# A change to a kernel

A Trainium2 kernel in Tile. Each change is traced through the code before it is run; then its result is given, and at the end why.

## The inputs

From the reference program:

~~~python
D_MODEL = 1024
BATCH = 1
SEQ = 512
DEPTH = 2
CHUNK = 64
PLE_DIM = 256
D_POOL = D_MODEL // 2
D_CONV = D_MODEL - D_POOL
POOL_WINDOWS = (2, 4, 8, 16)
POOL_GROUP = D_POOL // len(POOL_WINDOWS)
CONV_KERNEL = 31
HEAD_DIM = 64
N_HEADS = D_MODEL // HEAD_DIM
LEFT_CHUNKS = 8
BAND = (LEFT_CHUNKS + 1) * CHUNK
MAX_REL_DIST = 256
D_FF = ((8 * D_MODEL // 3) + 127) // 128 * 128
FFN_CONV_KERNEL = 3
N_EVEN = (DEPTH + 1) // 2
N_ODD = DEPTH // 2
DEEPNORM_ALPHA = (2 * DEPTH) ** 0.25
DEEPNORM_BETA = (8 * DEPTH) ** -0.25
LN_EPS = 1e-5
NEG_INF = -1e30
kernel_name = "hybrid_pool_conv_chunkattn_encoder"
_drawn_inputs = setup_inputs
def setup_inputs(seed: int = 0) -> dict:
    key = jax.random.key(seed)
    ks = jax.random.split(key, 32)
    f32 = jnp.float32
    def nrm(k, shape, scale):
        return jax.random.normal(k, shape, f32) * scale
    d_in_even = D_POOL + 2 * D_CONV
    return {
        "x": nrm(ks[0], (BATCH, SEQ, D_MODEL), 1.0),
        "p": nrm(ks[1], (DEPTH, BATCH, SEQ, PLE_DIM), 1.0),
        "mix_w_in": nrm(ks[2], (N_EVEN, D_MODEL, d_in_even), D_MODEL ** -0.5),
        "pool_w": nrm(ks[3], (N_EVEN, len(POOL_WINDOWS), POOL_GROUP, POOL_GROUP), POOL_GROUP ** -0.5),
        "pool_scale": 1.0 + nrm(ks[4], (N_EVEN, D_POOL), 0.1),
        "conv_dw_w": nrm(ks[5], (N_EVEN, CONV_KERNEL, D_CONV), CONV_KERNEL ** -0.5),
        "conv_dw_b": nrm(ks[6], (N_EVEN, D_CONV), 0.02),
        "conv_ln_g": 1.0 + nrm(ks[7], (N_EVEN, D_CONV), 0.02),
        "conv_ln_b": nrm(ks[8], (N_EVEN, D_CONV), 0.02),
        "mix_w_out": nrm(ks[9], (N_EVEN, D_MODEL, D_MODEL), D_MODEL ** -0.5 * DEEPNORM_BETA),
        "attn_w_qkv": nrm(ks[10], (N_ODD, D_MODEL, 3 * D_MODEL), D_MODEL ** -0.5),
        "attn_rel_bias": nrm(ks[11], (N_ODD, N_HEADS, 2 * MAX_REL_DIST + 1), 0.5),
        "attn_w_o": nrm(ks[12], (N_ODD, D_MODEL, D_MODEL), D_MODEL ** -0.5 * DEEPNORM_BETA),
        "ln_mix_g": 1.0 + nrm(ks[13], (DEPTH, D_MODEL), 0.02),
        "ln_mix_b": nrm(ks[14], (DEPTH, D_MODEL), 0.02),
        "ffn_w_up": nrm(ks[15], (DEPTH, D_MODEL, 2 * D_FF), D_MODEL ** -0.5),
        "ffn_dw_w": nrm(ks[16], (DEPTH, FFN_CONV_KERNEL, D_FF), FFN_CONV_KERNEL ** -0.5),
        "ffn_dw_b": nrm(ks[17], (DEPTH, D_FF), 0.02),
        "ffn_w_down": nrm(ks[18], (DEPTH, D_FF, D_MODEL), D_FF ** -0.5 * DEEPNORM_BETA),
        "ple_w_proj": nrm(ks[19], (DEPTH, PLE_DIM, D_MODEL), PLE_DIM ** -0.5),
        "ple_w_gate": nrm(ks[20], (DEPTH, D_MODEL, D_MODEL), D_MODEL ** -0.5),
        "ple_b_gate": nrm(ks[21], (DEPTH, D_MODEL), 0.02),
        "ln_ffn_g": 1.0 + nrm(ks[22], (DEPTH, D_MODEL), 0.02),
        "ln_ffn_b": nrm(ks[23], (DEPTH, D_MODEL), 0.02),
    }
def setup_inputs(seed=0):
    import zlib
    import numpy as np
    out = dict(_drawn_inputs(seed))
    spreads = {}
    factors = {'pool_scale': 2.896,
     'conv_dw_b': 8.0,
     'conv_ln_g': 8.0,
     'conv_ln_b': 8.0,
     'attn_rel_bias': 2.87,
     'ffn_dw_b': 8.0,
     'ple_b_gate': 8.0}
    for name, (base, spread) in spreads.items():
        noise = np.random.default_rng([zlib.crc32(name.encode()), seed]).standard_normal(out[name].shape)
        drawn = base * np.exp(spread * noise) if base else spread * noise
        out[name] = __import__('jax').numpy.asarray(drawn.astype(out[name].dtype))
    for name, factor in factors.items():
        out[name] = (out[name] * factor).astype(out[name].dtype)
    return out
~~~

## The kernel

This version passes the check below. Parts that the changes do not touch are left out, as marked.

~~~python
from collections import deque
from itertools import chain
import concourse.bass as bass
import concourse.tile as tile
from concourse import mybir
from concourse.masks import make_identity
from concourse._compat import with_exitstack
F32 = mybir.dt.float32
F32R = mybir.dt.float32r
AF = mybir.ActivationFunctionType
ALU = mybir.AluOpType
PSUM = bass.MemoryType.PSUM
P = 128
S = 512
D = 1024
KD = D // P
NT = S // P
DFF = 2816
KF = DFF // P
HD = 64
NH = 16
NP = NH // 2
TAPS = 31
PAD = TAPS - 1
POOL_WINDOWS = (2, 4, 8, 16)
CHUNKS = (6, 8, 8)
NB = 7
NRAW = 3
TICK = (6, 4)
LAG = 2
WARM = 2
NOSYNC = mybir.DependencyInfo(mybir.DependencyClass.NoSync, mybir.DependencyReason.DATA)
ALPHA = 4.0 ** 0.25
EPS = 1e-5
NEG = -1e30
C_DW = 0
C_DWB = C_DW + 4 * TAPS
C_CG = C_DWB + 4
C_CB = C_CG + 4
C_PS = C_CB + 4
C_FW = C_PS + 4
C_FB = C_FW + 2 * KF * 3
C_RC = C_FB + 2 * KF
C_N = C_RC + 16 * len(POOL_WINDOWS)
@with_exitstack
def trunk(ctx, tc, x, xt, pt, cols, w_in, w_pool, w_mo, w_qk, w_v, w_o, relb, rows, w_up, w_dn, w_pp, w_pg, out):
    nc = tc.nc
    vec, act, pool, pe = nc.vector, nc.scalar, nc.gpsimd, nc.tensor
    const = ctx.enter_context(tc.tile_pool(name="const", bufs=1))
    bcp = ctx.enter_context(tc.tile_pool(name="bcp", bufs=1))
    big = ctx.enter_context(tc.tile_pool(name="big", bufs=1))
    wp = ctx.enter_context(tc.tile_pool(name="wp", bufs=NB))
    sm = ctx.enter_context(tc.tile_pool(name="sm", bufs=2))
    psp = ctx.enter_context(tc.tile_pool(name="psp", bufs=4, space=PSUM))
    def psa():
        return psp.tile([P, 512], F32, tag="a", name="psa")
    def psb():
        return psp.tile([P, 512], F32, tag="b", name="psb")
    def split_into(hi, lo, src, eng=vec):
        act.copy(hi, src)
        eng.tensor_tensor(lo, src, hi.bitcast(F32), op=ALU.subtract)
    def mm3(o, ah, al, bh, bl, first, last):
        pe.matmul(o, lhsT=ah, rhs=bh, start=first, stop=False)
        pe.matmul(o, lhsT=ah, rhs=bl, start=False, stop=False)
        pe.matmul(o, lhsT=al, rhs=bh, start=False, stop=last)
    mark = [0]
    def pin(engines):
        ins = nc.cur_bb.bb.instructions
        for eng in engines:
            prev = None
            for i in ins[mark[0] :]:
                if i.engine == eng.engine:
                    if prev is not None:
                        tc.add_manual_dep(i, prev.name, NOSYNC, reason="written order")
                    prev = i
        mark[0] = len(ins)
    order = [w_in[u] for u in range(8)] + [w_pp[0], w_pp[1], w_pool] + [w_mo[u] for u in range(8)]
    order += [w_pg[u] for u in range(8)]
    def ffn_order(i):
        f0 = 0
        for nk in CHUNKS:
            order.extend(w_up[i][u] for u in range(2 * f0, 2 * (f0 + nk)))
            for h in range(2):
                u0 = h * (KF // 2) + f0 // 2
                order.extend(w_dn[i][u] for u in range(u0, u0 + nk // 2))
            f0 += nk
    ffn_order(0)
    order += [w_v[u] for u in range(8)] + [w_qk[u] for u in range(2 * NP)] + [w_o[u] for u in range(8)]
    for h in range(2):
        order += [w_pg[8 + 4 * h + u] for u in range(4)] + [w_pp[2 + h]]
    ffn_order(1)
    class Weights:
        def __init__(self):
            self.raw, self.parts = [], []
            self.taken = self.freed = 0
            self.lag, self.auto, self.eng = 0, True, vec
        def piece(self, n, cuts):
            ap = order[n]
            if n == len(self.raw):
                self.raw.append((wp.tile([P, 1024], F32, tag="wraw", name="wraw", bufs=NRAW), ap.shape[-1]))
            c = slice((0, *cuts)[-2], min(cuts[-1], ap.shape[-1]))
            nc.sync.dma_start(self.raw[n][0][:, c], ap[:, c])
        def load(self, n):
            while len(self.raw) < min(n, len(order)):
                self.piece(len(self.raw), (1024,))
        def split(self, cuts=None):
            raw, n = self.raw[len(self.parts)]
            hi = wp.tile([P, 1024], F32R, tag="whi", name="whi")
            lo = wp.tile([P, 1024], F32R, tag="wlo", name="wlo")
            self.parts.append((hi, lo))
            c0 = 0
            for c1 in cuts or (n,):
                split_into(hi[:, c0:c1], lo[:, c0:c1], raw[:, c0:c1], self.eng)
                c0 = c1
                if cuts:
                    yield
        def pump(self, most=NB):
            n = min(len(order), self.freed + NB - self.lag, len(self.parts) + most)
            while len(self.parts) < n:
                self.load(len(self.parts) + NRAW)
                for _ in self.split():
                    pass
            self.load(len(self.parts) + NRAW)
        def take(self):
            self.taken += 1
            while len(self.parts) < self.taken:
                self.pump_one()
            return self.parts[self.taken - 1]
        def pump_one(self):
            assert len(self.parts) < self.freed + NB
            self.load(len(self.parts) + NRAW)
            for _ in self.split():
                pass
        def free(self):
            self.freed += 1
            if self.auto:
                self.pump()
    W = Weights()
    def fm_gen(o, a):
        hi, lo = W.take()
        for k in range(KD):
            c = slice(k * P, k * P + P)
            mm3(o, hi[:, c], lo[:, c], a[0][:, k, :], a[1][:, k, :], k == 0, k == KD - 1)
            if k == KD // 2 - 1:
                yield
        W.free()
    def fm_tile(a):
        o = psa()
        for _ in fm_gen(o, a):
            pass
        return o
    def tm_mm(o, t, unit, kk, a, k0, first, last):
        ts = slice(t * P, (t + 1) * P)
        c = slice(kk * 512, (kk + 1) * 512)
        ah, al = a(k0 + kk)
        mm3(o, ah[:, ts], al[:, ts], unit[0][:, c], unit[1][:, c], first, last)
    def of(pair):
        return lambda k: (pair[0][:, k, :], pair[1][:, k, :])
    def tm_units(o, a, ks, nk):
        unit = None
        for k in ks:
            if k % 2 == 0:
                unit = W.take()
            for t in range(NT):
                tm_mm(o[t], t, unit, k % 2, a, k - k % 2, k == 0, k == nk - 1)
            if k % 2:
                W.free()
            yield
    def tm_first(o, a, nk):
        unit = W.take()
        for t in range(NT):
            for k in range(2):
                tm_mm(o[t], t, unit, k, a, 0, k == 0, k == nk - 1)
            if t == NT - 1:
                W.free()
            if t % 2:
                yield
    def run(gen):
        for _ in gen:
            pass
    class ByToken:
        def __init__(self, a, nk, alloc):
            self.a, self.nk, self.alloc = a, nk, alloc
            self.units, self.o, self.done = None, {}, [0] * NT
        def rest(self, t):
            self.mm(t, range(self.done[t], self.nk))
        def mm(self, t, ks=None):
            if self.units is None:
                self.units = [W.take() for _ in range(self.nk // 2)]
            if t not in self.o:
                self.o[t] = self.alloc()
            for k in range(self.nk) if ks is None else ks:
                self.done[t] = k + 1
                tm_mm(self.o[t], t, self.units[k // 2], k % 2, self.a, k - k % 2, k == 0, k == self.nk - 1)
                if t == NT - 1 and k % 2:
                    W.free()
    def pipeline(acc, pre, tr, mm, ev):
        W.eng = pool
        acc(0)
        acc(1)
        pre(0)
        acc(2)
        pre(1)
        tr(0)
        W.auto = False
        acc(3)
        W.pump(2)
        pre(2)
        W.auto = True
        W.pump()
        tr(1)
        mm(0)
# ... lines 213 to 220 left out
        W.eng = vec
        mm(3)
        ev(3)
    ident = const.tile([P, P], F32, name="ident")
    cst = const.tile([P, C_N], F32, name="cst")
    eps_t = const.tile([P, 1], F32, name="eps_t")
    nhalf = const.tile([P, 1], F32, name="nhalf")
    def col(i):
        return cst[:, i : i + 1]
    r = [const.tile([P, D], F32, name=f"r{t}") for t in range(NT)]
    A0 = (big.tile([P, 8, 512], F32R, name="a0h"), big.tile([P, 8, 512], F32R, name="a0l"))
    wa = big.tile([P, 4, D], F32, tag="a1h", name="wa")
    A1 = [None, big.tile([P, 8, 512], F32R, name="a1l")]
    def bcast_row(i, tag):
        t = bcp.tile([P, D], F32, tag=tag, name=tag)
        nc.sync.dma_start(t, rows[i : i + 1, :].broadcast_to([P, D]))
        return t
    H = (slice(0, 512), slice(512, 1024))
    class Norm:
        def __init__(self, row):
            self.g, self.b = bcast_row(row, "g"), bcast_row(row + 1, "b")
            self.st = [sm.tile([P, 2, 6], F32, tag="st", name="st", bufs=4) for _ in range(NT)]
        def stats(self, t, h):
            vec.bn_stats(self.st[t][:, h, :], r[t][:, H[h]])
        def moments(self, t):
            mv = sm.tile([P, 2], F32, tag="mv", name="mv")
            vec.bn_aggr(mv, self.st[t])
            ve = sm.tile([P, 1], F32, tag="ve", name="ve")
            vec.tensor_scalar(ve, mv[:, 1:2], EPS, None, op0=ALU.add)
            rs = sm.tile([P, 1], F32, tag="rs", name="rs")
            pool.tensor_tensor(rs, ve, nhalf, op=ALU.pow)
            return mv, rs
        def apply(self, t, mv, rs, h):
            c = H[h]
            vec.scalar_tensor_tensor(r[t][:, c], r[t][:, c], mv[:, 0:1], self.g[:, c], op0=ALU.subtract, op1=ALU.mult)
            vec.scalar_tensor_tensor(r[t][:, c], r[t][:, c], rs[:, 0:1], self.b[:, c], op0=ALU.mult, op1=ALU.add)
        def whole(self, t):
            mv, rs = self.moments(t)
            for h in range(2):
                self.apply(t, mv, rs, h)
    def transposed(t, dst):
        for h in range(2):
            p = psa()
            for f in range(4):
                pe.transpose(p[:, f * P : (f + 1) * P], r[t][:, h * 512 + f * P : h * 512 + (f + 1) * P], ident)
            dh = dst[0][:, 4 * h : 4 * h + 4, t * P : (t + 1) * P]
            dl = dst[1][:, 4 * h : 4 * h + 4, t * P : (t + 1) * P]
            split_into(dh, dl, p.rearrange("p (f c) -> p f c", f=4))
    def residual(t, h, o, scale):
        c = H[h]
        if scale:
            vec.scalar_tensor_tensor(r[t][:, c], r[t][:, c], ALPHA, o, op0=ALU.mult, op1=ALU.add)
        else:
            vec.tensor_tensor(r[t][:, c], r[t][:, c], o, op=ALU.add)
    class Gate:
        def __init__(self, h, bg, mp, tag, pp=None, pth=None):
            self.tag = tag
            self.h, self.bg, self.mp, self.pp, self.pth = h, bg, mp, pp, pth
            self.by = ByToken(of(A0), KD, psa)
            self.q, self.u = {}, None
        def mm(self, t):
            self.by.mm(t)
            if self.pp is None:
                if self.u is None:
                    self.u = W.take()
                self.q[t] = psb()
                for k in range(2):
                    tm_mm(self.q[t], t, self.u, k, of(self.pth), 0, k == 0, k == 1)
                if t == NT - 1:
                    W.free()
        def ev(self, t):
            c = H[self.h]
            s = self.mp.tile([P, 512], F32, tag=self.tag, name="gs", bufs=2)
            vec.tensor_tensor(s, self.by.o[t], self.bg[:, c], op=ALU.add)
            act.activation(s, s, AF.Sigmoid)
            q = self.q[t] if self.pp is None else self.pp[t][:, c]
            vec.tensor_tensor(s, s, q, op=ALU.mult)
            residual(t, self.h, s, True)
    def mix_to_gate(norm, by, gates):
        def pre(t):
            residual(t, 1, by.o[t], True)
            norm.stats(t, 1)
            norm.whole(t)
        pipeline(by.rest, pre, lambda t: transposed(t, A0), gates[0].mm, gates[0].ev)
        for t in range(NT):
            gates[1].mm(t)
            if t:
                gates[1].ev(t - 1)
        gates[1].ev(NT - 1)
    def feed_forward(i, nxt):
        with tc.tile_pool(name=f"ffn{i}", bufs=2, reuse_waits="tile") as fp:
            own = (fp.tile([P, 8, 512], F32R, name="hh", bufs=1), fp.tile([P, 8, 512], F32R, name="hl", bufs=1))
            norm = None
            f0 = 0
            for ci, nk in enumerate(CHUNKS):
                hh, hl = own if ci == 1 else A1
                for f in range(nk):
                    ft = f0 + f
                    pg = fm_tile(A0)
                    t = fp.tile([P, S], F32, tag="t", name="t", bufs=2)
# ... lines 321 to 326 left out
                    hr = fp.tile([P, S], F32, tag="hr", name="hr", bufs=2)
# ... lines 328 to 347 left out
                def pre(t):
                    residual(t, 1, by.o[t], False)
                    norm.stats(t, 1)
                    norm.whole(t)
                def final(t):
                    residual(t, 1, by.o[t], False)
                    norm.stats(t, 1)
                    mv, rs = norm.moments(t)
                    for h in range(2):
                        norm.apply(t, mv, rs, h)
                        nc.sync.dma_start(out[t * P : (t + 1) * P, H[h]], r[t][:, H[h]])
                if nxt:
                    pipeline(by.mm, pre, lambda t: transposed(t, A0), nxt.mm, nxt.ev)
                else:
                    for t in range(NT):
                        by.mm(t)
# ... lines 364 to 366 left out
    with tc.tile_pool(name="mix", bufs=1, reuse_waits="tile") as mp:
        xr = [mp.tile([P, D], F32, tag="pp", name="xr", bufs=4) for _ in range(4)]
        cuts = (256, 1024)
        W.piece(0, cuts[:1])
        nc.sync.dma_start(xr[0][:, H[0]], xt[0][:, H[0]])
        W.piece(1, cuts[:1])
        nc.sync.dma_start(xr[0][:, H[1]], xt[0][:, H[1]])
        W.piece(0, cuts)
        W.piece(1, cuts)
        for u in range(1, 4):
            nc.sync.dma_start(xr[u], xt[u])
        nc.sync.dma_start(cst, cols)
        W.load(3)
        vec.memset(eps_t, EPS)
        vec.memset(nhalf, -0.5)
        warm = mp.tile([P, S], F32, tag="sg", name="warm", bufs=2)
        vec.memset(warm, 0.0)
        act.activation(warm[:, :1], warm[:, :1], AF.Sigmoid)
        wps = psb()
        for n in range(WARM):
            pe.matmul(wps, lhsT=warm[:, :P], rhs=warm, start=True, stop=True)
        ones = mp.tile([P, P], F32, name="ones")
        pool.memset(ones, 1.0 / 512.0)
        glus = [mp.tile([P, PAD + S], F32, tag="glu", name="glu", bufs=4) for _ in range(4)]
        for g in glus:
            pool.memset(g[:, :PAD], 0.0)
        make_identity(nc, ident)
        bg, convs, hs = deque(), deque(), []
        def tap(on_pool):
            k, np_, nd, c, glu, h, acc = convs[0]
            w = col(C_DW + c * TAPS + k)
            src = glu[:, k : k + S]
            if on_pool:
                if np_ == 0:
                    act.activation(h, src, AF.Copy, scale=w)
                else:
                    pr = mp.tile([P, S], F32, tag="pr", name="pr", bufs=4)
                    act.activation(pr, src, AF.Copy, scale=w)
                    pool.tensor_tensor(h, h, pr, op=ALU.add)
                np_ += 1
            else:
                if nd == 0:
                    vec.tensor_scalar(acc, src, w, col(C_DWB + c), op0=ALU.mult, op1=ALU.add)
                else:
                    vec.scalar_tensor_tensor(acc, src, w, acc, op0=ALU.mult, op1=ALU.add)
                nd += 1
            convs[0] = (k + 1, np_, nd, c, glu, h, acc)
            if k + 1 == TAPS:
                convs.popleft()
                bg.append(lambda: vec.tensor_tensor(h, h, acc, op=ALU.add))
        def tick(n, m):
            for i in range(max(n, m)):
                if i < m and convs:
                    tap(True)
                if i < n:
                    if bg and (i % 2 == 0 or not convs):
                        bg.popleft()()
                    elif convs:
                        tap(False)
        def conv(c, pv, pg):
            sg = mp.tile([P, S], F32, tag="sg", name="sg", bufs=2)
            act.activation(sg, pg, AF.Sigmoid)
            glu = glus[c]
            vec.tensor_tensor(glu[:, PAD:], pv, sg, op=ALU.mult)
            h = mp.tile([P, S], F32, tag="h", name="h", bufs=4)
            hs.append(h)
            convs.append((0, 0, 0, c, glu, h, psb()))
        NW = len(POOL_WINDOWS)
        bands = mp.tile([P, NW, 256], F32R, name="bands")
        corr = [mp.tile([P, NW, 16], F32R, name=f"corr{e}") for e in range(2)]
        def make_bands():
            for g, win in enumerate(POOL_WINDOWS):
                m = mp.tile([P, 256], F32, tag="pm", name="pm", bufs=2)
                pool.memset(m, 1.0 / win)
                pool.affine_select(m, m, pattern=[[1, 256]], compare_op=ALU.is_ge, fill=0.0, base=0, channel_multiplier=-1)
                pool.affine_select(
                    m, m, pattern=[[-1, 256]], compare_op=ALU.is_ge, fill=0.0, base=win - 1, channel_multiplier=1
                )
                cm = mp.tile([P, 16], F32, tag="pc", name="pc", bufs=2)
                rc = cst[:, C_RC + 16 * g : C_RC + 16 * g + 16]
                vec.scalar_tensor_tensor(cm, rc, 1.0 / win, m[:, :16], op0=ALU.subtract, op1=ALU.mult)
                vec.tensor_scalar(cm, cm, float(win), None, op0=ALU.mult)
                split_into(corr[0][:, g, :], corr[1][:, g, :], cm)
                pool.affine_select(
                    m, m, pattern=[[1, 256]], compare_op=ALU.not_equal, fill=1.0 / win - 1.0, base=0, channel_multiplier=-1
                )
                act.copy(bands[:, g, :], m)
        am = (A1[1][:, 0:4, :], A1[1][:, 4:8, :])
        def group(t):
            ts = slice(t * P, (t + 1) * P)
            o = psa()
            ov = o.rearrange("p (u c) -> p u c", u=4)
            for k in range(KD):
                lhs = xr[k // 2][:, H[k % 2]][:, ts]
                pe.matmul(ov, lhsT=lhs, rhs=wa[:, :, k * P : (k + 1) * P], start=k == 0, stop=k == KD - 1)
            split_into(am[0][:, t, :], am[1][:, t, :], o)
        def window(g):
            o = psa()
            gs = slice(g * P, (g + 1) * P)
            for e in range(2):
                for t in (0, 2, 1, 3):
                    n = min(256, S - t * P)
                    lhs = am[e][:, t, gs]
                    pe.matmul(
                        o[:, t * P : t * P + n], lhsT=lhs, rhs=bands[:, g, :n], start=e == 0 and t == 0, stop=False
                    )
            for n, (e, c) in enumerate(((0, 0), (0, 1), (1, 0))):
                pe.matmul(o[:, :16], lhsT=am[e][:, 0, gs], rhs=corr[c][:, g, :], start=False, stop=n == 2)
            split_into(A1[0][:, g, :], A1[0][:, 4 + g, :], o)
        s0, s1 = W.split(cuts), W.split(cuts)
        o = [psa(), psa()]
        def x_split(k):
            c = H[k % 2]
            split_into(A0[0][:, k, :], A0[1][:, k, :], xr[k // 2][:, c])
        next(s0)
        x_split(0)
        next(s1)
        x_split(1)
        us = [W.take(), W.take()]
        for k in range(KD):
            c = slice(k * P, k * P + P)
            for i in range(2):
                mm3(o[i], us[i][0][:, c], us[i][1][:, c], A0[0][:, k, :], A0[1][:, k, :], k == 0, k == KD - 1)
            if k == 0:
                next(s0)
                next(s1)
            if k + 2 < KD:
                x_split(k + 2)
        W.lag, W.auto = LAG, False
        W.free()
        W.free()
        conv(0, *o)
        tick(4, 3)
        W.pump()
        for c in range(1, 4):
            pv = fm_tile(A0)
            tick(*TICK)
            W.pump()
            pg = fm_tile(A0)
            tick(*TICK)
            W.pump()
            conv(c, pv, pg)
            nc.sync.dma_start(wa[:, c, :], w_in[8 + c])
            if c == 1:
                nc.sync.dma_start(wa[:, 0, :], w_in[8])
        make_bands()
        for t in range(NT):
            nc.sync.dma_start(r[t], x[t * P : (t + 1) * P, :])
        for t in range(NT):
            group(t)
            tick(*TICK)
            W.pump()
        norm = Norm(0)
        pth = [mp.tile([P, 2, S], F32R, name=f"pth{e}") for e in range(2)]
        for k in range(2):
            raw = mp.tile([P, S], F32, tag="pr", name="ptr", bufs=4)
            nc.sync.dma_start(raw, pt[0][:, H[k]])
            split_into(pth[0][:, k, :], pth[1][:, k, :], raw)
        pp = [mp.tile([P, D], F32, tag="pp", name="pp", bufs=4) for _ in range(NT)]
        for h in range(2):
            u = W.take()
            for t in range(NT):
                o = psa()
                for k in range(2):
                    tm_mm(o, t, u, k, of(pth), 0, k == 0, k == 1)
                act.copy(pp[t][:, H[h]], o)
            W.free()
            tick(*TICK)
            W.pump()
            if h == 0:
                A1[0] = big.tile([P, 8, 512], F32R, tag="a1h", name="a1h")
                for g in range(NW):
                    window(g)
        W.auto = True
        while bg or convs:
            tick(2, 1)
        y = A1[:]
        wpl = W.take()
        for g in range(4):
            o = psa()
            gs = slice(g * P, (g + 1) * P)
            mm3(o, wpl[0][:, gs], wpl[1][:, gs], A1[0][:, g, :], A1[0][:, 4 + g, :], True, True)
            yh = y[0][:, g, :]
            act.activation(yh, o, AF.Copy, scale=col(C_PS + g))
            vec.scalar_tensor_tensor(y[1][:, g, :], o, col(C_PS + g), yh.bitcast(F32), op0=ALU.mult, op1=ALU.subtract)
        W.free()
        o = [psb() for _ in range(NT)]
        first = tm_units(o, of(y), range(KD), KD)
        pm = psa()
        for c in range(4):
            pe.matmul(pm, lhsT=ones, rhs=hs[c], start=c == 0, stop=c == 3)
        sqs = []
        for c in range(4):
            vec.tensor_tensor(hs[c], hs[c], pm, op=ALU.subtract)
            sq = mp.tile([P, S], F32, tag="pr", name="sq", bufs=4)
            act.activation(sq, hs[c], AF.Square)
            sqs.append(sq)
        next(first)
        next(first)
        pvr = psa()
        for t in range(NT):
            for c in range(4):
                pe.matmul(pvr[:, t : t + 1], lhsT=sqs[c][:, t * P : (t + 1) * P], rhs=ones[:, 0:1], start=c == 0, stop=c == 3)
        ve = sm.tile([P, NT], F32, tag="nm", name="ve4")
        vec.tensor_scalar(ve, pvr[:, :NT], EPS, None, op0=ALU.add)
        rs = sm.tile([P, NT], F32, tag="rc", name="rs4")
        pool.tensor_tensor(rs, ve, nhalf.broadcast_to([P, NT]), op=ALU.pow)
        next(first)
        dg = mp.tile([P, S], F32, tag="sg", name="dg", bufs=2)
        for t in range(NT):
            vec.tensor_scalar(dg[:, t * P : (t + 1) * P], ident, rs[:, t : t + 1], 512.0, op0=ALU.mult, op1=ALU.mult)
        rstd = psa()
        pe.matmul(rstd, lhsT=ones, rhs=dg, start=True, stop=True)
        next(first)
        for c in range(4):
            vec.tensor_tensor(hs[c], hs[c], rstd, op=ALU.mult)
            yb = mp.tile([P, S], F32, tag="pr", name="yb", bufs=4)
            act.activation(yb, hs[c], AF.Silu, bias=col(C_CB + c), scale=col(C_CG + c))
            split_into(y[0][:, 4 + c, :], y[1][:, 4 + c, :], yb)
        W.lag = 0
        run(first)
        for t in range(NT):
            residual(t, 0, o[t], True)
            norm.stats(t, 0)
        bgate = bcast_row(2, "bg")
        mix_to_gate(norm, ByToken(of(y), KD, psa), [Gate(h, bgate, mp, "sg", pp=pp) for h in range(2)])
    vv = [a.rearrange("p k c -> p (k c)").rearrange("p (t q e d) -> p t q e d", t=NT, q=4, e=4) for a in A1]
    def v_split(h, t, o):
        src = o.rearrange("p (q e d) -> p q e d", q=4, e=2)
        split_into(vv[h][:, t, :, 0:4:3, :], vv[h][:, t, :, 1:3, :], src)
    class V:
        by = ByToken(of(A0), KD, psa)
        mm = by.mm
        def ev(t):
            v_split(0, t, V.by.o[t])
    feed_forward(0, V)
    pin(())
    with tc.tile_pool(name="attn", bufs=1, reuse_waits="tile") as mp:
        o = [psb() for _ in range(NT)]
        run(tm_units(o, of(A0), range(KD), KD))
        for t in range(NT):
            v_split(1, t, o[t])
        qh, ql = ([mp.tile([P, S], F32R, name=f"q{n}{e}") for e in range(2)] for n in "hl")
        own = (slice(0, 64), slice(64, P))
        oth = own[::-1]
        for e in range(2):
            vec.memset(ql[e][oth[e], :].bitcast(F32), 0.0)
        ph, pl = (mp.tile([P, 1408], F32R, name=f"p{n}") for n in "hl")
        for a in (ph, pl):
            vec.memset(a[:, 896:1024].bitcast(F32), 0.0)
        at0 = mp.tile([P, 2, 4, S], F32R, name="at0")
        at1 = A1[0].rearrange("p (a k) c -> p a k c", a=2)
        def at(k):
            a = at0 if k < 4 else at1
            return a[:, 0, k % 4, :], a[:, 1, k % 4, :]
        kks = {}
        def project():
            for p in range(NP):
# ... lines 625 to 627 left out
                kk = kks[p] = [mp.tile([P, S], F32R, tag=f"kk{e}", name="kk", bufs=2) for e in range(2)]
# ... lines 629 to 646 left out
        SO = (0, 128, 384, 768)
        def load_bias(i):
            bt = bts[i] = mp.tile([P, S], F32, tag="bt", name="bt", bufs=2)
            nc.sync.dma_start(bt, relb[i])
            pool.memset(bt[:64, S - 64 :], NEG)
        def scores(i):
            p, e = divmod(i, 2)
            kk, bt = kks[p][e], bts[i]
            mx = sm.tile([P, NT], F32, tag="mx", name="mx")
            s = mp.tile([P, 1280], F32, tag="s", name="s", bufs=2)
# ... lines 657 to 666 left out
            nm = sm.tile([P, NT], F32, tag="nm", name="nm")
            vec.tensor_scalar(nm, mx, -1.0, None, op0=ALU.mult)
            ss[i] = (s, nm)
        def exps(i):
            s, nm = ss[i]
            sums = sm.tile([P, NT], F32, tag="sums", name="sums")
            for b in (3, 2, 1, 0):
                c = slice(SO[b], SO[b] + P * (b + 1))
                act.activation(s[:, c], s[:, c], AF.Exp, bias=nm[:, b : b + 1], accum_out=sums[:, b : b + 1])
            rc = sm.tile([P, NT], F32, tag="rc", name="rc")
            vec.reciprocal(rc, sums)
            for b in (3, 2, 1, 0):
                n = P * (b + 1)
                c = slice(SO[b], SO[b] + n)
                pool.tensor_tensor(s[:, c], s[:, c], rc[:, b : b + 1].broadcast_to([P, n]), op=ALU.mult)
        PO = (0, 512, 1152, 1024)
        def probs(i):
            s, _ = ss.pop(i)
            for js in ((0,), (1,), (3, 2)):
                bank = psb()
                n = 0
                for j in js:
                    for b in range(j, NT):
                        pe.transpose(bank[:, n : n + P], s[:, SO[b] + j * P : SO[b] + (j + 1) * P], ident)
                        n += P
                so = PO[js[0]]
                split_into(ph[:, so : so + n], pl[:, so : so + n], bank[:, :n])
        oos = {}
        def values(i):
            p, e = divmod(i, 2)
            if e == 0:
                oos[p] = mp.tile([P, S], F32, tag="oo", name="oo", bufs=1)
# ... lines 699 to 712 left out
        for _ in range(9):
# ... lines 714 to 717 left out
        def fill():
            nonlocal wo, wo0
            if wo is None:
                if next(proj, 0) != 0:
                    return
                wo0 = [psa() for _ in range(NT)]
                wo = chain(tm_first(wo0, at, KD), tm_units(wo0, at, range(2, KD), KD))
            next(wo)
# ... lines 726 to 751 left out
        pth = [ph[:, :D].rearrange("p (k t) -> p k t", k=2), pl[:, :D].rearrange("p (k t) -> p k t", k=2)]
        raw = mp.tile([P, D], F32, tag="s", name="ptr", bufs=2)
# ... lines 754 to 757 left out
    feed_forward(1, None)
def _fm(w, np):
    g = w.shape[1] // P
    return w.reshape(KD, P, g, P).transpose(2, 1, 0, 3).reshape(g, P, D)
def _tm(w, np):
    k, h = w.shape[0] // 256, w.shape[1] // 512
    w = w.reshape(k, 2, P, h, 512).transpose(3, 0, 2, 1, 4)
    return w.reshape(h * k, P, 1024)
def _pairs(a, b, np):
    k = a.shape[0]
    return np.stack([a.reshape(k, -1, P), b.reshape(k, -1, P)], axis=2).reshape(k, -1)
def kernel(**inputs):
# ... lines 770 to 775 left out
    w_in = v["mix_w_in"][0]
# ... lines 777 to 780 left out
    def cols(a):
        n, c = a.shape
        return a.reshape(n, c // P, P).transpose(2, 1, 0).reshape(P, -1)
# ... lines 784 to 814 left out
    args = [nc.dram_tensor(k, a.shape, mybir.dt.from_np(a.dtype), kind="ExternalInput").ap() for k, a in arrays.items()]
    args.append(nc.dram_tensor("out_0", (S, D), F32, kind="ExternalOutput").ap())
# ... lines 817 to 821 left out
~~~

## The check

Each version is built for the chip and then run in the instruction-level simulator with its race detector on. The run must end, and the outputs must be finite and agree with the reference within bounds. A version can fail by a data race, a semaphore race, a deadlock, NaN or inf, wrong values, a read of memory that it has not written, or a refusal by the build. The simulator fills memory that was never written with NaN and refuses most reads of bytes that still belong to an earlier tile. Tile gives a tile its slot at its first write; tiles of one tag take their slots in the order in which the code first writes them, while other ready work may be reordered; a deadlock over slots is found when the kernel is built.

## Change 1, to the kernel above

~~~diff
--- before.py
+++ after.py
@@ -1,5 +1,5 @@
 from collections import deque
-from itertools import chain
+from itertools import chain, cycle
 import concourse.bass as bass
 import concourse.tile as tile
 from concourse import mybir
@@ -29,6 +29,8 @@
 TICK = (6, 4)
 LAG = 2
 WARM = 2
+POOLED = range(8, 12)
+PE_TAPS = 2
 NOSYNC = mybir.DependencyInfo(mybir.DependencyClass.NoSync, mybir.DependencyReason.DATA)
 ALPHA = 4.0 ** 0.25
 EPS = 1e-5
@@ -51,11 +53,14 @@
     big = ctx.enter_context(tc.tile_pool(name="big", bufs=1))
     wp = ctx.enter_context(tc.tile_pool(name="wp", bufs=NB))
     sm = ctx.enter_context(tc.tile_pool(name="sm", bufs=2))
-    psp = ctx.enter_context(tc.tile_pool(name="psp", bufs=4, space=PSUM))
+    psp = ctx.enter_context(tc.tile_pool(name="psp", bufs=2, space=PSUM))
+    def bank(tag):
+        return psp.tile([P, 512], F32, tag=tag, name=f"ps{tag}", bufs=4 if tag == "b" else 2)
+    turns = cycle("aacc")
     def psa():
-        return psp.tile([P, 512], F32, tag="a", name="psa")
+        return bank(next(turns))
     def psb():
-        return psp.tile([P, 512], F32, tag="b", name="psb")
+        return bank("b")
     def split_into(hi, lo, src, eng=vec):
         act.copy(hi, src)
         eng.tensor_tensor(lo, src, hi.bitcast(F32), op=ALU.subtract)
@@ -74,7 +79,7 @@
                         tc.add_manual_dep(i, prev.name, NOSYNC, reason="written order")
                     prev = i
         mark[0] = len(ins)
-    order = [w_in[u] for u in range(8)] + [w_pp[0], w_pp[1], w_pool] + [w_mo[u] for u in range(8)]
+    order = [w_in[u] for u in range(12)] + [w_pool, w_mo[0], w_mo[1], w_pp[0], w_pp[1]] + [w_mo[u] for u in range(2, 8)]
     order += [w_pg[u] for u in range(8)]
     def ffn_order(i):
         f0 = 0
@@ -104,9 +109,13 @@
             while len(self.raw) < min(n, len(order)):
                 self.piece(len(self.raw), (1024,))
         def split(self, cuts=None):
-            raw, n = self.raw[len(self.parts)]
-            hi = wp.tile([P, 1024], F32R, tag="whi", name="whi")
-            lo = wp.tile([P, 1024], F32R, tag="wlo", name="wlo")
+            u = len(self.parts)
+            raw, n = self.raw[u]
+            if u in POOLED:
+                hi, lo = (w[:, u - POOLED[0], :] for w in wa)
+            else:
+                hi = wp.tile([P, 1024], F32R, tag="whi", name="whi")
+                lo = wp.tile([P, 1024], F32R, tag="wlo", name="wlo")
             self.parts.append((hi, lo))
             c0 = 0
             for c1 in cuts or (n,):
@@ -144,8 +153,8 @@
             if k == KD // 2 - 1:
                 yield
         W.free()
-    def fm_tile(a):
-        o = psa()
+    def fm_tile(a, alloc=psa):
+        o = alloc()
         for _ in fm_gen(o, a):
             pass
         return o
@@ -229,8 +238,8 @@
         return cst[:, i : i + 1]
     r = [const.tile([P, D], F32, name=f"r{t}") for t in range(NT)]
     A0 = (big.tile([P, 8, 512], F32R, name="a0h"), big.tile([P, 8, 512], F32R, name="a0l"))
-    wa = big.tile([P, 4, D], F32, tag="a1h", name="wa")
-    A1 = [None, big.tile([P, 8, 512], F32R, name="a1l")]
+    wa = [big.tile([P, 4, D], F32R, tag=f"a1{e}", name=f"wa{e}") for e in "hl"]
+    A1 = [None, None]
     def bcast_row(i, tag):
         t = bcp.tile([P, D], F32, tag=tag, name=tag)
         nc.sync.dma_start(t, rows[i : i + 1, :].broadcast_to([P, D]))
@@ -386,34 +395,62 @@
         for n in range(WARM):
             pe.matmul(wps, lhsT=warm[:, :P], rhs=warm, start=True, stop=True)
         ones = mp.tile([P, P], F32, name="ones")
-        pool.memset(ones, 1.0 / 512.0)
+        pool.memset(ones, 1.0)
+        nmean = mp.tile([P, P], F32, name="nmean")
+        pool.memset(nmean, -1.0 / P)
+        mcol = mp.tile([P, 1], F32, name="mcol")
+        pool.memset(mcol, 1.0 / 512.0)
         glus = [mp.tile([P, PAD + S], F32, tag="glu", name="glu", bufs=4) for _ in range(4)]
         for g in glus:
             pool.memset(g[:, :PAD], 0.0)
         make_identity(nc, ident)
         bg, convs, hs = deque(), deque(), []
+        early = cycle("abbabb")
+        def pse():
+            return bank(next(early))
+        def seed(n):
+            c, glu = n["c"], n["glu"]
+            n["acc"] = bank("c")
+            for k in range(PE_TAPS):
+                d = mp.tile([P, P], F32, tag="dt", name="dt", bufs=2)
+                act.activation(d, ident, AF.Copy, scale=col(C_DW + c * TAPS + k))
+                last = k == PE_TAPS - 1 and c < 2
+                pe.matmul(n["acc"], lhsT=d, rhs=glu[:, k : k + S], start=k == 0, stop=last)
+            if c >= 2:
+                pe.matmul(n["acc"], lhsT=nmean, rhs=hs[0], start=False, stop=True)
+            if c == 3:
+                bg.append(lambda: shift(0))
         def tap(on_pool):
-            k, np_, nd, c, glu, h, acc = convs[0]
+            n = convs[0]
+            k, c, h = n["k"], n["c"], n["h"]
             w = col(C_DW + c * TAPS + k)
-            src = glu[:, k : k + S]
+            src = n["glu"][:, k : k + S]
+            if n["acc"] is None:
+                seed(n)
             if on_pool:
-                if np_ == 0:
+                if n["np"] == 0:
                     act.activation(h, src, AF.Copy, scale=w)
                 else:
                     pr = mp.tile([P, S], F32, tag="pr", name="pr", bufs=4)
                     act.activation(pr, src, AF.Copy, scale=w)
                     pool.tensor_tensor(h, h, pr, op=ALU.add)
-                np_ += 1
+                n["np"] += 1
             else:
-                if nd == 0:
-                    vec.tensor_scalar(acc, src, w, col(C_DWB + c), op0=ALU.mult, op1=ALU.add)
-                else:
-                    vec.scalar_tensor_tensor(acc, src, w, acc, op0=ALU.mult, op1=ALU.add)
-                nd += 1
-            convs[0] = (k + 1, np_, nd, c, glu, h, acc)
-            if k + 1 == TAPS:
+                vec.scalar_tensor_tensor(n["acc"], src, w, n["acc"], op0=ALU.mult, op1=ALU.add)
+            n["k"] += 1
+            if n["k"] == TAPS:
                 convs.popleft()
-                bg.append(lambda: vec.tensor_tensor(h, h, acc, op=ALU.add))
+                bg.append(lambda: close(n))
+        def close(n):
+            c, h = n["c"], n["h"]
+            vec.scalar_tensor_tensor(h, h, col(C_DWB + c), n["acc"], op0=ALU.add, op1=ALU.add)
+            hs.append(h)
+            if c == 1:
+                shift(1)
+        def shift(c):
+            sh = bank("a")
+            pe.matmul(sh, lhsT=nmean, rhs=hs[0], start=True, stop=True)
+            vec.tensor_tensor(hs[c], hs[c], sh, op=ALU.add)
         def tick(n, m):
             for i in range(max(n, m)):
                 if i < m and convs:
@@ -429,8 +466,7 @@
             glu = glus[c]
             vec.tensor_tensor(glu[:, PAD:], pv, sg, op=ALU.mult)
             h = mp.tile([P, S], F32, tag="h", name="h", bufs=4)
-            hs.append(h)
-            convs.append((0, 0, 0, c, glu, h, psb()))
+            convs.append({"k": PE_TAPS, "np": 0, "c": c, "glu": glu, "h": h, "acc": None})
         NW = len(POOL_WINDOWS)
         bands = mp.tile([P, NW, 256], F32R, name="bands")
         corr = [mp.tile([P, NW, 16], F32R, name=f"corr{e}") for e in range(2)]
@@ -451,30 +487,40 @@
                     m, m, pattern=[[1, 256]], compare_op=ALU.not_equal, fill=1.0 / win - 1.0, base=0, channel_multiplier=-1
                 )
                 act.copy(bands[:, g, :], m)
-        am = (A1[1][:, 0:4, :], A1[1][:, 4:8, :])
+        make_bands()
+        am = []
         def group(t):
             ts = slice(t * P, (t + 1) * P)
-            o = psa()
+            o = pse()
             ov = o.rearrange("p (u c) -> p u c", u=4)
             for k in range(KD):
-                lhs = xr[k // 2][:, H[k % 2]][:, ts]
-                pe.matmul(ov, lhsT=lhs, rhs=wa[:, :, k * P : (k + 1) * P], start=k == 0, stop=k == KD - 1)
-            split_into(am[0][:, t, :], am[1][:, t, :], o)
-        def window(g):
-            o = psa()
-            gs = slice(g * P, (g + 1) * P)
-            for e in range(2):
-                for t in (0, 2, 1, 3):
-                    n = min(256, S - t * P)
-                    lhs = am[e][:, t, gs]
-                    pe.matmul(
-                        o[:, t * P : t * P + n], lhsT=lhs, rhs=bands[:, g, :n], start=e == 0 and t == 0, stop=False
-                    )
-            for n, (e, c) in enumerate(((0, 0), (0, 1), (1, 0))):
-                pe.matmul(o[:, :16], lhsT=am[e][:, 0, gs], rhs=corr[c][:, g, :], start=False, stop=n == 2)
-            split_into(A1[0][:, g, :], A1[0][:, 4 + g, :], o)
+                ks = slice(k * P, (k + 1) * P)
+                mm3(ov, A0[0][:, k, ts], A0[1][:, k, ts], wa[0][:, :, ks], wa[1][:, :, ks], k == 0, k == KD - 1)
+            a = mp.tile([P, 2, S], F32R, tag="pp", name="am", bufs=4)
+            split_into(a[:, 0, :], a[:, 1, :], o)
+            am.append(a)
+        def windows():
+            o = [pse() for _ in range(NW)]
+            for ts in ((0, 2, 1), (3,)):
+                for g in range(NW):
+                    gs = slice(g * P, (g + 1) * P)
+                    for t in ts:
+                        n = min(256, S - t * P)
+                        for e in range(2):
+                            pe.matmul(
+                                o[g][:, t * P : t * P + n],
+                                lhsT=am[t][:, e, gs],
+                                rhs=bands[:, g, :n],
+                                start=t + e == 0,
+                                stop=t == 3 and e == 1,
+                            )
+                        if t == 0:
+                            for e, c in ((0, 0), (0, 1), (1, 0)):
+                                pe.matmul(o[g][:, :16], lhsT=am[0][:, e, gs], rhs=corr[c][:, g, :], start=False, stop=False)
+                    if ts == (3,):
+                        split_into(A1[0][:, g, :], A1[1][:, g, :], o[g])
         s0, s1 = W.split(cuts), W.split(cuts)
-        o = [psa(), psa()]
+        o = [pse(), pse()]
         def x_split(k):
             c = H[k % 2]
             split_into(A0[0][:, k, :], A0[1][:, k, :], xr[k // 2][:, c])
@@ -499,87 +545,110 @@
         tick(4, 3)
         W.pump()
         for c in range(1, 4):
-            pv = fm_tile(A0)
+            pv = fm_tile(A0, pse)
             tick(*TICK)
             W.pump()
-            pg = fm_tile(A0)
+            pg = fm_tile(A0, pse)
             tick(*TICK)
             W.pump()
             conv(c, pv, pg)
-            nc.sync.dma_start(wa[:, c, :], w_in[8 + c])
-            if c == 1:
-                nc.sync.dma_start(wa[:, 0, :], w_in[8])
-        make_bands()
+        ptr = mp.tile([P, 2, S], F32, name="ptr")
+        nc.sync.dma_start(ptr, pt[0].rearrange("p (k t) -> p k t", k=2))
         for t in range(NT):
             nc.sync.dma_start(r[t], x[t * P : (t + 1) * P, :])
+        for _ in POOLED:
+            W.take()
+            W.free()
         for t in range(NT):
             group(t)
             tick(*TICK)
             W.pump()
         norm = Norm(0)
-        pth = [mp.tile([P, 2, S], F32R, name=f"pth{e}") for e in range(2)]
+        A1[:] = (big.tile([P, 8, 512], F32R, tag=f"a1{e}", name=f"a1{e}") for e in "hl")
+        windows()
+        pth = [a[:, 4:6, :] for a in A1]
         for k in range(2):
-            raw = mp.tile([P, S], F32, tag="pr", name="ptr", bufs=4)
-            nc.sync.dma_start(raw, pt[0][:, H[k]])
-            split_into(pth[0][:, k, :], pth[1][:, k, :], raw)
+            split_into(pth[0][:, k, :], pth[1][:, k, :], ptr[:, k, :])
+        tick(*TICK)
+        W.pump()
+        y = A1[:]
+        wpl = W.take()
+        for g in range(4):
+            o = pse()
+            gs = slice(g * P, (g + 1) * P)
+            mm3(o, wpl[0][:, gs], wpl[1][:, gs], y[0][:, g, :], y[1][:, g, :], True, True)
+            yh = y[0][:, g, :]
+            act.activation(yh, o, AF.Copy, scale=col(C_PS + g))
+            vec.scalar_tensor_tensor(y[1][:, g, :], o, col(C_PS + g), yh.bitcast(F32), op0=ALU.mult, op1=ALU.subtract)
+        W.free()
+        tick(3, 2)
+        W.pump()
+        o = [psb() for _ in range(NT)]
+        first = tm_units(o, of(y), range(KD), KD)
+        for k in range(4):
+            next(first)
+            tick(3, 2)
+            W.pump()
+        pvr = bank("c")
+        def sums(c):
+            sq = mp.tile([P, S], F32, tag="sg", name="sq", bufs=2)
+            act.activation(sq, hs[c], AF.Square)
+            for n, a in enumerate((sq, hs[c])):
+                for t in range(NT):
+                    i = n * NT + t
+                    pe.matmul(
+                        pvr[:, i : i + 1],
+                        lhsT=a[:, t * P : (t + 1) * P],
+                        rhs=mcol,
+                        start=c == 0 and i == 0,
+                        stop=c == 3 and i == 2 * NT - 1,
+                        skip_group_check=True,
+                    )
         pp = [mp.tile([P, D], F32, tag="pp", name="pp", bufs=4) for _ in range(NT)]
         for h in range(2):
             u = W.take()
             for t in range(NT):
-                o = psa()
+                q = bank("a")
                 for k in range(2):
-                    tm_mm(o, t, u, k, of(pth), 0, k == 0, k == 1)
-                act.copy(pp[t][:, H[h]], o)
+                    tm_mm(q, t, u, k, of(pth), 0, k == 0, k == 1)
+                act.copy(pp[t][:, H[h]], q)
+                if h == 0 and t < 3 and t < len(hs):
+                    sums(t)
+                if h == 0:
+                    tick(2, 1)
             W.free()
-            tick(*TICK)
+            if h == 0:
+                while bg or convs:
+                    tick(2, 1)
+                for c in range(min(3, len(hs)), 4):
+                    pass
             W.pump()
-            if h == 0:
-                A1[0] = big.tile([P, 8, 512], F32R, tag="a1h", name="a1h")
-                for g in range(NW):
-                    window(g)
         W.auto = True
-        while bg or convs:
-            tick(2, 1)
-        y = A1[:]
-        wpl = W.take()
-        for g in range(4):
-            o = psa()
-            gs = slice(g * P, (g + 1) * P)
-            mm3(o, wpl[0][:, gs], wpl[1][:, gs], A1[0][:, g, :], A1[0][:, 4 + g, :], True, True)
-            yh = y[0][:, g, :]
-            act.activation(yh, o, AF.Copy, scale=col(C_PS + g))
-            vec.scalar_tensor_tensor(y[1][:, g, :], o, col(C_PS + g), yh.bitcast(F32), op0=ALU.mult, op1=ALU.subtract)
-        W.free()
-        o = [psb() for _ in range(NT)]
-        first = tm_units(o, of(y), range(KD), KD)
-        pm = psa()
-        for c in range(4):
-            pe.matmul(pm, lhsT=ones, rhs=hs[c], start=c == 0, stop=c == 3)
-        sqs = []
-        for c in range(4):
-            vec.tensor_tensor(hs[c], hs[c], pm, op=ALU.subtract)
-            sq = mp.tile([P, S], F32, tag="pr", name="sq", bufs=4)
-            act.activation(sq, hs[c], AF.Square)
-            sqs.append(sq)
-        next(first)
-        next(first)
-        pvr = psa()
-        for t in range(NT):
-            for c in range(4):
-                pe.matmul(pvr[:, t : t + 1], lhsT=sqs[c][:, t * P : (t + 1) * P], rhs=ones[:, 0:1], start=c == 0, stop=c == 3)
-        ve = sm.tile([P, NT], F32, tag="nm", name="ve4")
-        vec.tensor_scalar(ve, pvr[:, :NT], EPS, None, op0=ALU.add)
+        done = 3
+        for c in range(done, 4):
+            sums(c)
+        mean = sm.tile([P, NT], F32, tag="nm", name="mean")
+        vec.tensor_copy(mean, pvr[:, NT : 2 * NT])
+        sqm = sm.tile([P, NT], F32, tag="sqm", name="sqm")
+        vec.scalar_tensor_tensor(sqm, mean, -1.0, mean, op0=ALU.mult, op1=ALU.mult)
+        ve = sm.tile([P, NT], F32, tag="ve4", name="ve4")
+        vec.scalar_tensor_tensor(ve, pvr[:, :NT], EPS, sqm, op0=ALU.add, op1=ALU.add)
         rs = sm.tile([P, NT], F32, tag="rc", name="rs4")
         pool.tensor_tensor(rs, ve, nhalf.broadcast_to([P, NT]), op=ALU.pow)
-        next(first)
-        dg = mp.tile([P, S], F32, tag="sg", name="dg", bufs=2)
-        for t in range(NT):
-            vec.tensor_scalar(dg[:, t * P : (t + 1) * P], ident, rs[:, t : t + 1], 512.0, op0=ALU.mult, op1=ALU.mult)
-        rstd = psa()
-        pe.matmul(rstd, lhsT=ones, rhs=dg, start=True, stop=True)
-        next(first)
+        both = []
+        for n in range(2):
+            if n:
+                vec.tensor_tensor(mean, mean, rs, op=ALU.mult)
+            dg = mp.tile([P, S], F32, tag="sg", name="dg", bufs=2)
+            v = mean if n else rs
+            for t in range(NT):
+                vec.tensor_scalar(dg[:, t * P : (t + 1) * P], ident, v[:, t : t + 1], None, op0=ALU.mult)
+            b = bank("c")
+            pe.matmul(b, lhsT=ones, rhs=dg, start=True, stop=True)
+            both.append(b)
         for c in range(4):
-            vec.tensor_tensor(hs[c], hs[c], rstd, op=ALU.mult)
+            vec.tensor_tensor(hs[c], hs[c], both[0], op=ALU.mult)
+            vec.tensor_tensor(hs[c], hs[c], both[1], op=ALU.subtract)
             yb = mp.tile([P, S], F32, tag="pr", name="yb", bufs=4)
             act.activation(yb, hs[c], AF.Silu, bias=col(C_CB + c), scale=col(C_CG + c))
             split_into(y[0][:, 4 + c, :], y[1][:, 4 + c, :], yb)
~~~

### Trace

1. The diff in order.
- Imports `cycle`; adds `POOLED` = 8..11 and `PE_TAPS` = 2.
- PSUM tags become `a`:2, `c`:2, `b`:4. `psa()` cycles `aacc`; `psb()` is `b`.
- `order` takes `w_in` 0..11, then `w_pool`, `w_mo` 0 and 1, `w_pp` 0 and 1, `w_mo` 2..7.
- `split` sends units 8..11 into `wa`, two F32R tiles of tags `a1h` and `a1l`.
- `fm_tile` gains `alloc`; `A1` starts as two Nones.
- `ones` becomes 1.0; `nmean`, `mcol`, `pse`, `seed`, `close`, `shift` are new; `convs` holds dicts.
- `make_bands()` moves up; `group` reads `A0` and the split `wa`; `am` takes tag `pp`; `windows` replaces `window`.
- `ptr` is loaded whole; `pth` lives in `A1[:, 4:6, :]`; pool projection and half of `first` precede `pp`.
- Layer-norm sums use `pvr` columns 0..7, guarded by `len(hs)`; the result uses `both`.

2. PSUM total: 2 + 2 + 4 = 8 banks of one [P,512] F32 each, exactly PSUM.

3. Does any slot of `a`, `b` or `c` starve in the mix? `pse` goes a b b a b b. First pair: a, b. For c=1: b, a; c=2: b, b; c=3: a, b. Groups: b, a, b, b. Windows: a, b, b, a, all four live, using two of each tag. Projection: b, b, a, b. Then `psb` four times holds all `b`, and `pp` uses only `a`. `shift(1)` needs one `a` while `pv` of c=3 holds one; two exist. No starvation.

4. Tag `c`: accumulators 0 and 1 overlap, as do 2 and 3. Whether accumulator 2 finds a slot depends on when `close(0)` is emitted, so the ticks are run.

5. Each conv now needs 29 taps, k = 2..30. `tick(4, 3)` gives conv 0 seven; c=1 gives 20 more: 27. First tick of c=2: i=0 does taps 28 and 29 and queues `close(0)`; i=1 seeds conv 1; i=2 runs `close(0)`; conv 1 ends at 7. Next ticks: 17, then 27 in c=3. The last tick of c=3 finishes conv 1, seeds conv 2 with `hs[0]` present, and runs `close(1)` and `shift(1)`; conv 2 has 7.

6. Groups: conv 2 reaches 17, 27, then 29 in the third tick, queueing `close(2)`; i=1 seeds conv 3 and queues `shift(0)`; i=2 runs `close(2)`; i=4 runs `shift(0)`. Conv 3 has 6, then 16, then 26 after the tick behind `windows()`. In the `tick(3, 2)` after `wpl`: taps 27 and 28 at i=0, 29 at i=1, and with `convs` empty `close(3)` runs at once. Accumulators 2 and 3 each follow the close of 0 and 1.

7. Can `if h == 0 and t < 3 and t < len(hs)` skip a sum? By step 6, `len(hs)` is 4 before `pvr` is allocated. So `sums(0)`, `sums(1)`, `sums(2)` run at t = 0, 1, 2, and `done = 3` gives `sums(3)`. The loop whose body is `pass` loses nothing.

8. Are the shifts consistent? `seed` for c=2 and 3 adds `nmean` times `hs[0]`; `shift(1)` and `shift(0)` use the same matrix. All read `hs[0]` before `shift(0)` overwrites it, since seed 3 queues it after its own matmul. Every chunk loses the same per-token value, which layer norm cancels. All shifts precede `sums`.

9. Tap coverage: the PE covers 0 and 1, `glu[:, 0:512]` and `[1:513]`; the left pad was memset. The first tap of each conv is a pool one, so `h` is written by `AF.Copy` before `h + pr`. The bias moved to `close`. `vec` accumulates on data the matmul wrote with its group closed; later access is Tile-ordered on that bank.

10. `pvr` bits: `start` only at c=0, i=0. The Trainium skill says this clears has-written bits over the whole bank, so columns 1..7 overwrite first and add for c=1..3. Values: E[x²] in 0..3, mean in 4..7, through 1/512. `sqm` is minus mean squared; `ve` reads one PSUM tensor. With `ones` = 1, `both[0]` is rs and `both[1]` mean·rs; h·rs − mean·rs is right. `both` takes the slots of accumulator 3 and of `pvr`, whose reads come earlier.

11. Windows bits: each group owns a bank; t=0, e=0 starts over columns 0:256, t=2 overwrites 256:512, t=1 adds on 128:384, t=3 adds on 384:512 and stops. The correction touches 0:16. Every column is written before it is added to, and the split follows t=3.

12. Weights: takes 0..7, then 8..11, `wpl` 12, `first` k=0 and 2 take 13 and 14, `pp` 15 and 16, `first` resumes with `w_mo` 2 and 3, and `ByToken` gets 4..7. That matches `order`. Pooled units use none of the seven slots, so `freed + NB` only overcounts. They are freed before the groups read `wa`, but `wa` is reused only by the later `A1` tiles of the same tags.

13. `A1` first write versus `wa`: groups are the last readers of `wa`, and all precede `windows()`. `am[t]` takes the slot of `xr[t]`, whose last reader is now `x_split`; `pp` takes the slots of `am` after the windows. `pth` in rows 4:6 is read by `pp` before `y[.., 4 + c]` overwrites it, a tracked order.

14. Group operands: `wa[:, :, ks]` is [P,4,128], 512 columns, F32R on both sides, against `A0`, still x. Space in `mix`: minus 8 KiB of `pth`, plus 4 KiB `ptr` and under 2 KiB others. `make_bands` follows the DMA of `cst`. VectorE instructions take one PSUM tensor each: `close`, `shift`, `hs` times `both`.

15. Does the `aacc` split starve later users of `psa`? Any four consecutive tiles hold two of each tag, so the four of `wo0` fit. In the mix pipeline: acc0 a, acc1 a, acc2 c, tr(0) c and a (acc0 released by `pre(0)`), acc3 a (acc1 released by `pre(1)`), tr(1) c, c, mm(0) a. The remaining order in `pipeline`, `scores` and `values` is left out, so nothing is concluded from it.

16. Weighing: no certain fault emerged. The riskiest new access is the `sums` guard on `hs`, closed by `tick(3, 2)` after `wpl`, which runs `close(3)` first. Residual risk lies in slot order within unseen lines under the split tags. The forecast is a pass.

Verdict before the run: it passes the check (chance of passing: 80 in 100).

### Result

The version passed the check.

## Why change 1 passed

A near version was refused by the build:

~~~text
ValueError: Not enough space for pool "mix" with 67.15625 kb per partition, max_allocated=0 in MemoryType.SB. There was 59.96875 kb per partition left
  Pool allocated at kernel.py:376
  line 890, in kernel: trunk(tc, *args)
~~~

From that version to this one (the hunks that bear on the fault; one other is left out):

~~~diff
--- before.py
+++ after.py
@@ -418,5 +418,7 @@
                 pe.matmul(n["acc"], lhsT=d, rhs=glu[:, k : k + S], start=k == 0, stop=last)
             if c >= 2:
-                pe.matmul(n["acc"], lhsT=nmean, rhs=h0, start=False, stop=True)
+                pe.matmul(n["acc"], lhsT=nmean, rhs=hs[0], start=False, stop=True)
+            if c == 3:
+                bg.append(lambda: shift(0))
         def tap(on_pool):
             n = convs[0]
@@ -440,17 +442,14 @@
                 convs.popleft()
                 bg.append(lambda: close(n))
-        h0 = None
         def close(n):
-            nonlocal h0
             c, h = n["c"], n["h"]
             vec.scalar_tensor_tensor(h, h, col(C_DWB + c), n["acc"], op0=ALU.add, op1=ALU.add)
-            if c == 0:
-                h0 = mp.tile([P, S], F32, tag="h0", name="h0", bufs=1)
-                act.copy(h0, h)
-            if c < 2:
-                sh = pse()
-                pe.matmul(sh, lhsT=nmean, rhs=h0, start=True, stop=True)
-                vec.tensor_tensor(h, h, sh, op=ALU.add)
             hs.append(h)
+            if c == 1:
+                shift(1)
+        def shift(c):
+            sh = bank("a")
+            pe.matmul(sh, lhsT=nmean, rhs=hs[0], start=True, stop=True)
+            vec.tensor_tensor(hs[c], hs[c], sh, op=ALU.add)
         def tick(n, m):
             for i in range(max(n, m)):
@@ -554,8 +553,6 @@
             W.pump()
             conv(c, pv, pg)
-        pth = [mp.tile([P, 2, S], F32R, name=f"pth{e}") for e in range(2)]
-        raws = [mp.tile([P, S], F32, tag="pr", name="ptr", bufs=4) for k in range(2)]
-        for k in range(2):
-            nc.sync.dma_start(raws[k], pt[0][:, H[k]])
+        ptr = mp.tile([P, 2, S], F32, name="ptr")
+        nc.sync.dma_start(ptr, pt[0].rearrange("p (k t) -> p k t", k=2))
         for t in range(NT):
             nc.sync.dma_start(r[t], x[t * P : (t + 1) * P, :])
@@ -573,4 +567,7 @@
         A1[:] = (big.tile([P, 8, 512], F32R, tag=f"a1{e}", name=f"a1{e}") for e in "hl")
         windows()
+        pth = [a[:, 4:6, :] for a in A1]
+        for k in range(2):
+            split_into(pth[0][:, k, :], pth[1][:, k, :], ptr[:, k, :])
         tick(*TICK)
         W.pump()
@@ -595,5 +592,5 @@
         pvr = bank("c")
         def sums(c):
-            sq = mp.tile([P, S], F32, tag="sq", name="sq", bufs=2)
+            sq = mp.tile([P, S], F32, tag="sg", name="sq", bufs=2)
             act.activation(sq, hs[c], AF.Square)
             for n, a in enumerate((sq, hs[c])):
~~~

The easiest place to break was SBUF space. The near version's message puts "mix" at 67.15625 KiB per partition against 59.96875 left. Its differing lines account for that:
- It kept two `pth` tiles in the pool (8 KiB), now `pth = [a[:, 4:6, :] for a in A1]`.
- It had `h0` (2 KiB), now `hs[0]` read directly.
- It gave `sq` its own tag with two buffers (4 KiB), now `tag="sg"`.
- It staged the projection input in tag `pr`; this version adds `ptr` (4 KiB).

The net is 10 KiB less, so 57.15625 KiB. Summing this version's tiles gives the same: `pp` 16, `pr` 8, `h` 8, `glu` 8.5 padded, `sg` 4, `bands` 4, `ptr` 4, `pm` 2, `dt` 1, `ones` and `nmean` 1, `corr` 0.5, `pc` 0.125, `mcol` 0.03125. If the same room remains, 2.8125 KiB is spare.

The sharing is sound. Rows 4:6 of `A1` stay free until `y[0][:, 4 + c, :]`, written after `pp` has read `pth`. Reading `hs[0]` unshifted holds because `shift(0)` is queued only after the matmul that seeds chunk 3.

The deciding rule, that a pool must fit the space left, comes from the message.

On a chip. No chip run of this version is shown, and a pass in the simulator leaves that open.

The trace in hindsight. The forecast was right. Step 14 decided the space question: 8 KiB out, 4 KiB in and 1.53125 KiB of others, so the pool shrinks from 59.625 to 57.15625 KiB. It gave no total, and step 16 ranked the `sums` guard above space. Steps 5 to 8 close the new accumulator order; their counts 7, 27, 17, 26 and 29 recount correctly. Steps 12 and 13 close the reuse of `wa`, `A1` and `pp`. Step 15 left the unseen parts of `pipeline`, `scores` and `values` open; the result settles that the split tags do not deadlock there.

To carry over. When a change adds tiles to a pool that is nearly full, sum every tag times its buffers with padding, and for each tile moved into shared storage find the last read before the bytes are rewritten.
